# A change to a kernel

A Trainium2 kernel in Tile. Each change is traced through the code before it is run; then its result is given, and at the end why.

## The inputs

From the reference program:

~~~python
D_MODEL = 2048
BATCH = 1
SEQ = 256
DEPTH = 2
MEM_LEN = 256
N_BRANCH = 4
BRANCH_W = 1024
POOL_GROUPS = 4
POOL_WINDOWS = (2, 4, 8, 16)
POOL_GW = BRANCH_W // POOL_GROUPS
MLA_HEADS = 8
Q_LORA = 512
KV_LORA = 512
QK_NOPE = 128
QK_ROPE = 64
QK_HEAD = QK_NOPE + QK_ROPE
V_HEAD = 128
ROPE_THETA = 10000.0
CONV_W = 3
XATTN_HEADS = 4
XATTN_HEAD_DIM = BRANCH_W // XATTN_HEADS
Q_BLOCK = 128
EPS = 1e-6
IN_SPLITS = (BRANCH_W, BRANCH_W, Q_LORA, KV_LORA, QK_ROPE, BRANCH_W, BRANCH_W, BRANCH_W, BRANCH_W, BRANCH_W, BRANCH_W, BRANCH_W, N_BRANCH * D_MODEL)
N_IN = 9 * BRANCH_W + Q_LORA + KV_LORA + QK_ROPE + N_BRANCH * D_MODEL
kernel_name = 'hybrid_gated_pool_mla_conv_memxattn'
_drawn_inputs = setup_inputs
def setup_inputs(seed: int = 0) -> dict:
    key = jax.random.key(seed)
    ks = jax.random.split(key, 24)
    f32 = jnp.float32
    def nrm(k, shape, scale):
        return jax.random.normal(k, shape, f32) * scale
    def gain(k, shape):
        return 1.0 + 0.02 * jax.random.normal(k, shape, f32)
    offs = jax.random.randint(ks[2], (BATCH, 1), 0, 4096, dtype=jnp.int32)
    positions = offs + jnp.arange(SEQ, dtype=jnp.int32)[None, :]
    return {
        'x': nrm(ks[0], (BATCH, SEQ, D_MODEL), 1.0),
        'mem': nrm(ks[1], (BATCH, MEM_LEN, D_MODEL), 1.0),
        'positions': positions,
        'norm_g': gain(ks[3], (DEPTH, D_MODEL)),
        'w_in': nrm(ks[4], (DEPTH, D_MODEL, N_IN), D_MODEL ** -0.5),
        'gate_b': nrm(ks[5], (DEPTH, N_BRANCH * D_MODEL), 0.02),
        'pool_w': nrm(ks[6], (DEPTH, POOL_GROUPS, POOL_GW, POOL_GW), POOL_GW ** -0.5),
        'pool_scale': gain(ks[7], (DEPTH, BRANCH_W)),
        'q_a_norm_g': gain(ks[8], (DEPTH, Q_LORA)),
        'kv_a_norm_g': gain(ks[9], (DEPTH, KV_LORA)),
        'w_uq': nrm(ks[10], (DEPTH, Q_LORA, MLA_HEADS * QK_HEAD), Q_LORA ** -0.5),
        'w_ukv': nrm(ks[11], (DEPTH, KV_LORA, MLA_HEADS * (QK_NOPE + V_HEAD)), KV_LORA ** -0.5),
        'mla_q_norm_g': gain(ks[12], (DEPTH, QK_HEAD)),
        'mla_k_norm_g': gain(ks[13], (DEPTH, QK_HEAD)),
        'conv_w': nrm(ks[14], (DEPTH, CONV_W, BRANCH_W), CONV_W ** -0.5),
        'mem_norm_g': gain(ks[15], (DEPTH, D_MODEL)),
        'w_mem_kv': nrm(ks[16], (DEPTH, D_MODEL, 2 * BRANCH_W), D_MODEL ** -0.5),
        'xattn_q_norm_g': gain(ks[17], (DEPTH, XATTN_HEAD_DIM)),
        'xattn_k_norm_g': gain(ks[18], (DEPTH, XATTN_HEAD_DIM)),
        'w_branch': nrm(ks[19], (DEPTH, N_BRANCH, BRANCH_W, D_MODEL), BRANCH_W ** -0.5),
        'w_out': nrm(ks[20], (DEPTH, D_MODEL, D_MODEL), D_MODEL ** -0.5),
    }
def setup_inputs(seed=0):
    import zlib
    import numpy as np
    out = dict(_drawn_inputs(seed))
    spreads = {}
    factors = {'gate_b': 8.0,
     'pool_scale': 7.44,
     'q_a_norm_g': 8.0,
     'kv_a_norm_g': 8.0,
     'mla_q_norm_g': 8.0,
     'mla_k_norm_g': 8.0,
     'mem_norm_g': 8.0,
     'xattn_q_norm_g': 8.0,
     'xattn_k_norm_g': 8.0}
    for name, (base, spread) in spreads.items():
        noise = np.random.default_rng([zlib.crc32(name.encode()), seed]).standard_normal(out[name].shape)
        drawn = base * np.exp(spread * noise) if base else spread * noise
        out[name] = __import__('jax').numpy.asarray(drawn.astype(out[name].dtype))
    for name, factor in factors.items():
        out[name] = (out[name] * factor).astype(out[name].dtype)
    return out
~~~

## The kernel

This version passes the check below. Parts that the changes do not touch are left out, as marked.

~~~python
import math
from contextlib import ExitStack
import numpy as np
import concourse.bass as bass
import concourse.tile as tile
from concourse import mybir
from concourse._compat import with_exitstack
F32 = mybir.dt.float32
F32R = mybir.dt.float32r
I32 = mybir.dt.int32
AF = mybir.ActivationFunctionType
ALU = mybir.AluOpType
AX = mybir.AxisListType
P = 128
CK = 2
D = 2048
S = 256
DEPTH = 2
KT = D // P
EPS = 1e-6
WINDOWS = (2, 4, 8, 16)
OFF = {
# ... lines 23 to 25 left out
VEC_ROWS = {
# ... lines 27 to 29 left out
NVEC = 76
# ... lines 31 to 33 left out
BRANCH_OF = {"pool": 0, "mla": 1, "conv": 2, "mem": 3}
def shape_consts():
    c = np.zeros((P, NCONST), np.float32)
    c[:, C_ID : C_ID + P] = np.eye(P, dtype=np.float32)
    q = np.arange(P)[:, None]
    k = np.arange(P)[None, :]
    diag = np.where(k <= q, 0.0, -1e30).astype(np.float32)
    c[:, C_MASK : C_MASK + P] = diag
    c[:, C_MASK + 2 * P : C_MASK + 3 * P] = diag
    t = np.arange(16)
    for g, w in enumerate(WINDOWS):
        c[:, C_FIX + 16 * g : C_FIX + 16 * (g + 1)] = (w / np.minimum(t + 1, w)).astype(np.float32)
# ... lines 46 to 51 stand in the diff
        num = 2 ** (e + 60)
        two_pi = 6283185307179586476925286766559005768394338798750211641949889
        frac = (num * 10**60 // two_pi) % 2**60
        f = frac / 2.0**60
        if f > 0.5:
            f -= 1.0
        hi = round(f * 4096) / 4096.0
        parts.append((hi, f - hi))
# ... lines 60 to 68 stand in the diff
    cp = ctx.enter_context(tc.tile_pool(name="cp", bufs=1))
# ... lines 70 to 76 stand in the diff
    uid = [0]
    def nm(s):
# ... lines 79 to 85 stand in the diff
        return msp.tile([P, 512], F32, tag="ms", name=nm("ms"))
    def small(n, s="sm"):
        return sp.tile([P, n], F32, tag=f"s{n}", name=nm(s), bufs=12)
    def t2(s):
        return tp.tile([P, 512], F32, tag="t2", name=nm(s), bufs=8)
    def opnd():
        return op.tile([P, 2, 2, S], F32R, tag="op", name=nm("op"))
    cst = cp.tile([P, NCONST], F32, name="cst")
    nc.scalar.dma_start(cst, consts)
# ... lines 95 to 127 stand in the diff
        return v.rearrange("(o n) -> o n", o=1).broadcast_to([P, v.shape[0]])
    def gcol(vec, name, i):
        c = VEC_ROWS[name][0] + i
        return vec["gt"][:, c : c + 1]
    def rsqrt_mean(ss, n, inv_d):
        w = sp.tile([P, 5, n], F32, tag=f"rs{n}", name=nm("rs"), bufs=12)
        v, y, a, sh, y2 = (w[:, i, :] for i in range(5))
        V.tensor_scalar(v, ss, inv_d, EPS, ALU.mult, ALU.add)
        V.tensor_scalar(sh.bitcast(I32), v.bitcast(I32), 1, None, ALU.logical_shift_right)
        V.tensor_scalar(y.bitcast(I32), sh.bitcast(I32), -1.0, float(0x5F3759DF), ALU.mult, ALU.add)
        for _ in range(3):
            V.scalar_tensor_tensor(a, y, -0.5, y, ALU.mult, ALU.mult)
            V.tensor_tensor(a, a, v, ALU.mult)
            V.scalar_tensor_tensor(y2, a, 1.5, y, ALU.add, ALU.mult)
            y, y2 = y2, y
        return y
    def sumsq(dst, src, width):
        j = t2("junk")
# ... lines 146 to 152 stand in the diff
        pool = [t2("rt") for _ in range(6)]
        used = [0]
        def w64(s):
            i = used[0]
# ... lines 157 to 161 left out
        def rint(src, scale):
            r = w64("ri")
            V.tensor_scalar(r, src, scale, None, ALU.mult)
            r2 = w64("ri")
# ... lines 166 to 169 left out
        parts = turn_parts()
        s_hi = cp.tile([P, 2, 32], F32, name="s_hi")
        s_lo = cp.tile([P, 2, 32], F32, name="s_lo")
        for n, i in enumerate((2, 1, 0)):
# ... lines 174 to 177 left out
            hi, lo = parts[i]
# ... lines 179 to 203 left out
    def rope(dst, src, nh, tabs):
        w = t2("rp")
        m1, m2 = (w[:, 256 * i : 256 * i + 128 * nh].rearrange("p (t h a b) -> p t h a b", t=2, h=nh, a=2) for i in range(2))
        for t in range(2):
            shp = [P, nh, 2, 32]
            c = tabs["cos"][:, t : t + 1, :].unsqueeze(1).broadcast_to(shp)
            s = tabs["sin"][:, t : t + 1, :].unsqueeze(1).broadcast_to(shp)
            s4 = src[t].rearrange("p h (a b) -> p h a b", a=2)
            V.tensor_tensor(m1[:, t], s4, c, ALU.mult)
            V.tensor_tensor(m2[:, t], s4, s, ALU.mult)
# ... lines 214 to 236 stand in the diff
                    hh = o[:, kk % 2, 0, t * P : (t + 1) * P]
                    hl = o[:, kk % 2, 1, t * P : (t + 1) * P]
                    T.matmul(ps[:, t, :n], hh, hi[:, k, :], start=kk == 0, stop=False)
                    T.matmul(ps[:, t, :n], hh, lo[:, k, :], start=False, stop=False)
                    T.matmul(ps[:, t, :n], hl, hi[:, k, :], start=False, stop=kk == kt - 1)
        return ps
# ... lines 243 to 257 stand in the diff
        V.tensor_tensor(dst, ps[:, :, :S], tmp, ALU.add)
    def split(o, src):
        A.copy(o[:, :, 0, :], src)
        V.tensor_tensor(o[:, :, 1, :], src, o[:, :, 0, :].bitcast(F32), ALU.subtract)
    def transposed_operands(src, gname, vec, ntile):
        outs = []
        for f0 in range(0, ntile, 2):
            ps = ms()
            pv = ps.rearrange("p (j s) -> p j s", j=2)
# ... lines 267 to 270 left out
            if gname is None:
                split(o, pv)
            else:
                for j in range(2):
                    g = gcol(vec, gname, f0 + j)
                    A.activation(o[:, j, 0, :], pv[:, j, :], AF.Copy, scale=g)
                    V.scalar_tensor_tensor(
                        o[:, j, 1, :], pv[:, j, :], g, o[:, j, 0, :].bitcast(F32), ALU.mult, ALU.subtract
# ... lines 279 to 341 stand in the diff
                for i in range(2):
                    for t in range(2):
# ... lines 344 to 355 stand in the diff
            A.activation(sg, z[:, sl, :], AF.Sigmoid)
            V.tensor_tensor(z[:, sl, :], z[:, sl, :], sg, ALU.mult)
        return z
    def softmax_rows(src, dst, spans, r, nr):
        n = len(spans)
        w = small(4 * n, "smx").rearrange("p (i n) -> p i n", i=4)
        mx, nb, sm, rec = (w[:, i, :] for i in range(4))
        for i, (a, b) in enumerate(spans):
            V.tensor_reduce(mx[:, i : i + 1], src[:, a:b], AX.X, ALU.max)
        V.scalar_tensor_tensor(nb, mx, -1.0, r, ALU.mult, ALU.mult)
        for i, (a, b) in enumerate(spans):
            A.activation(
                dst[:, a:b], src[:, a:b], AF.Exp, bias=nb[:, i : i + 1], scale=r[:, i : i + 1], accum_out=sm[:, i : i + 1]
            )
# ... lines 370 to 382 stand in the diff
                A.activation(sq, q[:, sl, :], AF.Square)
                pr = ms()
                for t in range(2):
                    for n in range(2):
                        T.matmul(
                            pr[:, t : t + 1], sq[:, n, t * P : (t + 1) * P], ones, start=n == 0, stop=n == 1
                        )
                r = rsqrt_mean(pr[:, :2], 2, 1.0 / 256)
                r2 = cp.tile([P, 2], F32, tag="rq", name=nm("rq"), bufs=4)
                V.tensor_scalar(r2, r, 1.0 / 16, None, ALU.mult)
                rq.append(r2)
                for n in range(2):
                    V.tensor_scalar(q[:, 2 * i + n, :], q[:, 2 * i + n, :], vec["gx"][:, n : n + 1], None, ALU.mult)
            xq.append(q)
        return xq, rq
    def xattn_heads(xq, rq, kT, vv):
        for hd in range(4):
            q = xq[hd // 2]
            f0 = 2 * (hd % 2)
            ps = ms()
            for t in range(2):
                for n in range(2):
                    T.matmul(
                        ps[:, t * S : (t + 1) * S], q[:, f0 + n, t * P : (t + 1) * P], kT[:, 2 * hd + n, :],
                        start=n == 0, stop=n == 1,
                    )
            pb = tp.tile([P, 512], F32, tag="pb", name=nm("pb"), bufs=2)
# ... lines 410 to 427 left out
    def gated_out(parts_a, parts_b):
        outs = []
        for a, b in zip(parts_a, parts_b):
            for i in range(2):
                sl = slice(2 * i, 2 * i + 2)
                V.tensor_tensor(a[:, sl, :], a[:, sl, :], b[:, sl, :], ALU.mult)
                o = opnd()
                split(o, a[:, sl, :])
# ... lines 436 to 442 stand in the diff
        r = rsqrt_mean(ss, 2, 1.0 / 512)
        cq = t4("cqn")[:, :1024].rearrange("p (t c) -> p t c", t=2)
# ... lines 445 to 453 stand in the diff
        for t in range(2):
            sumsq(ss[:, t : t + 1], ck[:, t, :512], 512)
            sumsq(kss[:, t : t + 1], ck[:, t, 512:], 64)
        r = rsqrt_mean(ss, 2, 1.0 / 512)
        for t in range(2):
            V.tensor_scalar(ck[:, t, :512], ck[:, t, :512], r[:, t : t + 1], None, ALU.mult)
        ckT = transposed_operands(ck, "kv_a_norm_g", vec, 4)
        krg = t2("krg")[:, :128].rearrange("p (t c) -> p t c", t=2)
        for t in range(2):
            V.tensor_tensor(krg[:, t, :], ck[:, t, 512:], vec["gk"][:, P:], ALU.mult)
# ... lines 464 to 505 stand in the diff
                T.transpose(pt[:, h, t * P : (t + 1) * P], qg[:, t, h, :P], ident)
        A.copy(qT, pt)
        pt = ms().rearrange("p (j s) -> p j s", j=2)
        for h in range(2):
            for t in range(2):
                T.transpose(pt[:, h, t * P : (t + 1) * P], kn[:, t, h, :], ident)
        V.tensor_copy(kT, pt)
        pt = ms().rearrange("p (j s) -> p j s", j=2)
        for i in range(2):
# ... lines 515 to 520 stand in the diff
            rs = slice(64 * h, 64 * (h + 1))
            for t in range(2):
                o = ps[:, 0:P] if t == 0 else ps[:, P : 3 * P]
                nk = P * (t + 1)
                T.matmul(o, qT[:, h, t * P : (t + 1) * P], kT[:, h, :nk], start=True, stop=False)
                T.matmul(o, rT[rs, 0, t * P : (t + 1) * P], rT[rs, 1, :nk], start=False, stop=True)
            sm = tp.tile([P, 512], F32, tag="pb", name=nm("sm"), bufs=2)[:, :384]
# ... lines 528 to 536 left out
            T.matmul(po[:, :S], vt[:, 0, h, :], pT[:, :S], start=True, stop=False)
            T.matmul(po[:, P:S], vt[:, 1, h, :], pT[:, 2 * P : 3 * P], start=False, stop=True)
            yf = t2("yf")[:, :S]
            V.tensor_tensor(yf, po[:, :S], smz[:, (2 * hp + h) % 4, :], ALU.mult)
            A.copy(y[:, h, 0, :], yf)
            V.tensor_tensor(y[:, h, 1, :], yf, y[:, h, 0, :].bitcast(F32), ALU.subtract)
        ys.append(y)
# ... lines 544 to 551 stand in the diff
                nc.gpsimd.memset(v[:, :, :16], 0.0)
                fm_sum(v[:, :, 16:], ps)
                s = v
                sh = 1
                while sh < w:
                    n = t4("ps")[:, :544].rearrange("p (n s) -> p n s", n=2)
                    a = 2 * sh - 1
                    V.tensor_tensor(n[:, :, a:], s[:, :, a:], s[:, :, a - sh : 272 - sh], ALU.add)
                    s = n
                    sh *= 2
                fix = cst[:, C_FIX + 16 * g : C_FIX + 16 * (g + 1)].unsqueeze(1).broadcast_to([P, 2, 16])
                V.tensor_tensor(s[:, :, 16:32], s[:, :, 16:32], fix, ALU.mult)
                V.scalar_tensor_tensor(s[:, :, 16:], s[:, :, 16:], 1.0 / w, v[:, :, 16:], ALU.mult, ALU.subtract)
                o = opnd()
# ... lines 566 to 575 stand in the diff
                for j in range(2):
                    for k in range(2):
                        fm_tile(ps, j, hi, lo, mixed[g], k, 2 * i + k, j * P, k == 0, k == 1)
                y = t2("yp").rearrange("p (n s) -> p n s", n=2)
# ... lines 580 to 584 left out
                o = opnd()
                split(o, y)
                ys.append(o)
        return ys
    def conv_branch(l, vec, h):
# ... lines 590 to 600 stand in the diff
            y = cc
            for n in range(4):
                w = [gcol(vec, "conv_w", 8 * j + 4 * b + n) for j in range(3)]
                V.tensor_scalar(y[:, n, :], u[:, n, 0:S], w[0], None, ALU.mult)
# ... lines 605 to 615 stand in the diff
        bi = BRANCH_OF[branch]
        mT = []
# ... lines 618 to 629 stand in the diff
            else:
                V.tensor_tensor(g, g, pb, ALU.mult)
                V.tensor_tensor(mg, mg, g, ALU.add)
            if last:
# ... lines 634 to 663 stand in the diff
        y_pool = pool_branch(l, vec, h)
        gates(l, h, y_mem, "mem", merged, False, False)
        y_conv = conv_branch(l, vec, h)
# ... lines 667 to 680 stand in the diff
    import concourse.tile as _tile
# ... lines 682 to 695 stand in the diff
    with _tile.TileContext(nc) as tc:
        tile_hybrid_trunk(tc, *args)
    r = _run(nc, [arrays], core_ids=[0])
    got = tuple(r.results[0][f"out_{i}_dram"] for i in range(len(_OUTS)))
    return got[0]
~~~

## The check

Each version is built for the chip and then run in the instruction-level simulator with its race detector on. The run must end, and the outputs must be finite and agree with the reference within bounds. A version can fail by a data race, a semaphore race, a deadlock, NaN or inf, wrong values, a read of memory that it has not written, or a refusal by the build. The simulator fills memory that was never written with NaN and refuses most reads of bytes that still belong to an earlier tile. Tile gives a tile its slot at its first write; tiles of one tag take their slots in the order in which the code first writes them, while other ready work may be reordered; a deadlock over slots is found when the kernel is built.

## Change 1, to the kernel above

~~~diff
--- before.py
+++ after.py
@@ -46,6 +46,35 @@
     c[:, C_INV : C_INV + 32] = (10000.0 ** (-np.arange(0, 64, 2) / 64.0)).astype(np.float32)
     c[:, C_ONE : C_ONE + 2] = 1.0
     return c
+def weight_plan():
+    plan, off = {}, 0
+    def add(name, c0, n, nk, kt):
+        nonlocal off
+        plan[name, c0] = (off, n, nk, kt)
+        off += P * kt * n
+    def fm(name):
+        for b in range(4):
+            add("in", OFF[name] + 256 * b, 256, 4, KT)
+    for e in range(4):
+        add("mem_kv", 512 * e, 512, 2, KT)
+    add("in", OFF["cq"], 512, 2, KT)
+    for b in range(2):
+        add("in", OFF["ckv"] + 288 * b, 288, 2, KT)
+    fm("xq")
+    for hp in range(4):
+        add("uq", 384 * hp, 384, 2, 4)
+        add("ukv", 512 * hp, 512, 2, 4)
+    for name in ("mz", "xz", "pv", "pz", "cc", "cx", "cb", "cz"):
+        fm(name)
+    for b in range(2):
+        add("pool", 512 * b, 256, 4, 4)
+    for bi in range(4):
+        for e in range(4):
+            add("in", OFF["gate"] + bi * D + 512 * e, 512, 2, KT)
+            add(f"br{bi}", 512 * e, 512, 2, 8)
+    for e in range(4):
+        add("out", 512 * e, 512, 2, KT)
+    return plan, off
 def turn_parts():
     parts = []
     for e in (0, 12, 24):
@@ -60,9 +89,7 @@
     return parts
 @with_exitstack
 def tile_hybrid_trunk(
-    ctx: ExitStack, tc: tile.TileContext, x, mem, positions, norm_g, w_in, gate_b, pool_w, pool_scale,
-    q_a_norm_g, kv_a_norm_g, w_uq, w_ukv, mla_q_norm_g, mla_k_norm_g, conv_w, mem_norm_g, w_mem_kv,
-    xattn_q_norm_g, xattn_k_norm_g, w_branch, w_out, consts, out,
+    ctx: ExitStack, tc: tile.TileContext, x, xT, mem, memT, positions, vectors, mla_g, gate_b, weights, consts, out,
 ):
     nc = tc.nc
     V, A, T = nc.vector, nc.scalar, nc.tensor
@@ -70,7 +97,7 @@
     big = ctx.enter_context(tc.tile_pool(name="big", bufs=1))
     wp = ctx.enter_context(tc.tile_pool(name="wp", bufs=1))
     op = ctx.enter_context(tc.tile_pool(name="op", bufs=16))
-    tp = ctx.enter_context(tc.tile_pool(name="tp", bufs=5))
+    tp = ctx.enter_context(tc.tile_pool(name="tp", bufs=7))
     sp = ctx.enter_context(tc.tile_pool(name="sp", bufs=4))
     accp = ctx.enter_context(tc.tile_pool(name="accp", bufs=3, space=bass.MemoryType.PSUM))
     msp = ctx.enter_context(tc.tile_pool(name="msp", bufs=2, space=bass.MemoryType.PSUM))
@@ -79,7 +106,7 @@
         uid[0] += 1
         return f"{s}{uid[0]}"
     def t4(s):
-        return tp.tile([P, 1088], F32, tag="t4", name=nm(s))
+        return tp.tile([P, 1152], F32, tag="t4", name=nm(s))
     def acc():
         return accp.tile([P, 2, 512], F32, tag="acc", name=nm("acc"))
     def ms():
@@ -95,33 +122,20 @@
     ident = cst[:, C_ID : C_ID + P]
     mask = cst[:, C_MASK : C_MASK + 3 * P]
     ones = cst[:, C_ONE : C_ONE + 1]
-    xs = big.tile([P, 2, D], F32, name="xs")
-    xv = x[0].rearrange("(t p) d -> p t d", p=P)
-    for b in range(4):
-        nc.sync.dma_start(xs[:, :, 512 * b : 512 * (b + 1)], xv[:, :, 512 * b : 512 * (b + 1)])
-    vec_aps = {
-        "norm_g": norm_g, "mem_norm_g": mem_norm_g, "pool_scale": pool_scale, "q_a_norm_g": q_a_norm_g,
-        "kv_a_norm_g": kv_a_norm_g, "xattn_q_norm_g": xattn_q_norm_g, "xattn_k_norm_g": xattn_k_norm_g,
-    }
+    plan, _ = weight_plan()
+    x1d = ctx.enter_context(tc.tile_pool(name="dr", bufs=1, space=bass.MemoryType.DRAM)).tile([P, 2, D], F32, name="x1d")
     def load_vectors(l):
-        rows = tp.tile([P, P], F32, tag="vrow", name=nm("vrow"), bufs=1)
-        for name, (r0, n) in VEC_ROWS.items():
-            if name == "conv_w":
-                src = conv_w[l].rearrange("j (r c) -> (j r) c", c=P)
-            else:
-                src = vec_aps[name][l].rearrange("(r c) -> r c", c=P)
-            nc.scalar.dma_start(rows[r0 : r0 + n, :], src)
-        ps = ms()
-        T.transpose(ps[:, :NVEC], rows[:NVEC, :], ident[:NVEC, :NVEC])
         gt = cp.tile([P, NVEC], F32, name=f"gt{l}")
-        V.tensor_copy(gt, ps[:, :NVEC])
+        nc.scalar.dma_start(gt, vectors[l])
+        return gt
+    def derived_vectors(l, gt):
         gx = cp.tile([P, 2], F32, name=f"gx{l}")
         a, b = VEC_ROWS["xattn_q_norm_g"][0], VEC_ROWS["xattn_k_norm_g"][0]
         V.tensor_tensor(gx, gt[:, a : a + 2], gt[:, b : b + 2], ALU.mult)
         gq = cp.tile([P, 192], F32, name=f"gq{l}")
         gk = cp.tile([P, 192], F32, name=f"gk{l}")
-        nc.scalar.dma_start(gq, bcast_rows(mla_q_norm_g[l]))
-        nc.scalar.dma_start(gk, bcast_rows(mla_k_norm_g[l]))
+        nc.gpsimd.dma_start(gq, bcast_rows(mla_g[l, 0]))
+        nc.gpsimd.dma_start(gk, bcast_rows(mla_g[l, 1]))
         V.tensor_tensor(gq[:, :P], gq[:, :P], gk[:, :P], ALU.mult)
         return {"gt": gt, "gx": gx, "gq": gq, "gk": gk}
     def bcast_rows(v):
@@ -146,7 +160,7 @@
         A.activation(j[:, :width], src, AF.Square, accum_out=dst)
     def rope_tables():
         pos = cp.tile([P, 2], I32, name="pos")
-        nc.scalar.dma_start(pos, positions[0].rearrange("(t p) -> p t", p=P), allow_slow_non_contiguous=True)
+        nc.gpsimd.dma_start(pos, positions[0].rearrange("(t p) -> p t", p=P), allow_slow_non_contiguous=True)
         posf = cp.tile([P, 2], F32, name="posf")
         V.tensor_copy(posf, pos)
         tabs = {}
@@ -214,23 +228,22 @@
         d5 = dst.rearrange("p t h (a b) -> p t h a b", a=2)
         V.tensor_tensor(d5[:, :, :, 0, :], m1[:, :, :, 0, :], m2[:, :, :, 1, :], ALU.subtract)
         V.tensor_tensor(d5[:, :, :, 1, :], m1[:, :, :, 1, :], m2[:, :, :, 0, :], ALU.add)
-    def wchunk(src, nk, n):
-        raw = wp.tile([P, CK * 512], F32, tag="raw", name=nm("raw"), bufs=4)
-        hi = wp.tile([P, CK * 512], F32R, tag="hi", name=nm("hi"), bufs=3)
-        lo = wp.tile([P, CK * 512], F32R, tag="lo", name=nm("lo"), bufs=3)
+    def wchunks(l, name, c0):
+        off, n, nk, kt = plan[name, c0]
         m = nk * n
-        dst = raw[:, :m]
-        nc.sync.dma_start(dst.rearrange("p (k n) -> p k n", n=n), src)
-        A.copy(hi[:, :m], raw[:, :m])
-        V.tensor_tensor(lo[:, :m], raw[:, :m], hi[:, :m].bitcast(F32), ALU.subtract)
-        return hi[:, :m].rearrange("p (k n) -> p k n", n=n), lo[:, :m].rearrange("p (k n) -> p k n", n=n)
-    def wload(w2d, k0, nk, c0, n):
-        return wchunk(w2d[k0 * P : (k0 + nk) * P, c0 : c0 + n].rearrange("(k p) n -> p k n", p=P), nk, n)
-    def tm_block(lhs, w2d, c0, n, kt):
+        for k0 in range(0, kt, nk):
+            raw = wp.tile([P, 1024], F32, tag="raw", name=nm("raw"), bufs=4)
+            hi = wp.tile([P, 1024], F32R, tag="hi", name=nm("hi"), bufs=3)
+            lo = wp.tile([P, 1024], F32R, tag="lo", name=nm("lo"), bufs=3)
+            o = off + P * n * k0
+            nc.sync.dma_start(raw[:, :m], weights[l, o : o + P * m].rearrange("(p m) -> p m", p=P))
+            A.copy(hi[:, :m], raw[:, :m])
+            V.tensor_tensor(lo[:, :m], raw[:, :m], hi[:, :m].bitcast(F32), ALU.subtract)
+            yield k0, nk, kt, n, *(w[:, :m].rearrange("p (k n) -> p k n", n=n) for w in (hi, lo))
+    def tm_block(lhs, l, name, c0):
         ps = acc()
-        for k0 in range(0, kt, CK):
-            hi, lo = wload(w2d, k0, CK, c0, n)
-            for k in range(CK):
+        for k0, nk, kt, n, hi, lo in wchunks(l, name, c0):
+            for k in range(nk):
                 kk = k0 + k
                 o = lhs[kk // 2]
                 for t in range(2):
@@ -243,15 +256,14 @@
     def fm_tile(ps, j, hi, lo, o, half, k, n0, first, last):
         T.matmul(ps[:, j, :], hi[:, k, n0 : n0 + P], o[:, half].rearrange("p a s -> p (a s)"), start=first, stop=False)
         T.matmul(ps[:, j, :S], lo[:, k, n0 : n0 + P], o[:, half, 0, :], start=False, stop=last)
-    def fm_block(rhs, w2d, c0, kt):
-        slots = [acc(), acc()]
-        for k0 in range(0, kt, CK):
-            hi, lo = wload(w2d, k0, CK, c0, 512)
-            for nt in range(4):
-                for k in range(CK):
+    def fm_block(rhs, l, name, c0):
+        ps = acc()
+        for k0, nk, kt, n, hi, lo in wchunks(l, name, c0):
+            for j in range(2):
+                for k in range(nk):
                     kk = k0 + k
-                    fm_tile(slots[nt // 2], nt % 2, hi, lo, rhs[kk // 2], kk % 2, k, nt * P, kk == 0, kk == kt - 1)
-        return slots
+                    fm_tile(ps, j, hi, lo, rhs[kk // 2], kk % 2, k, j * P, kk == 0, kk == kt - 1)
+        return ps
     def fm_sum(dst, ps):
         tmp = t2("fmt").rearrange("p (n s) -> p n s", n=2)
         A.copy(tmp, ps[:, :, S:])
@@ -279,63 +291,92 @@
                     )
             outs.append(o)
         return outs
-    def row_rstd(src):
+    def rows_rstd(blocks):
         parts = small(8, "ssp")
-        for b in range(4):
-            for t in range(2):
-                sumsq(parts[:, 4 * t + b : 4 * t + b + 1], src[:, t, 512 * b : 512 * (b + 1)], 512)
+        for b, blk in enumerate(blocks):
+            for t in range(2):
+                sumsq(parts[:, 4 * t + b : 4 * t + b + 1], blk[:, t, :], 512)
         ss = small(2, "ss")
         V.tensor_reduce(ss, parts.rearrange("p (t b) -> p t b", t=2), AX.X, ALU.add)
-        return rsqrt_mean(ss, 2, 1.0 / D)
-    def normed_operands(src, gname, vec, in_place):
-        r = row_rstd(src)
+        r = cp.tile([P, 2], F32, name=nm("rstd"))
+        V.tensor_copy(r, rsqrt_mean(ss, 2, 1.0 / D))
+        return r
+    def load_rows(src, q):
+        sv = src.rearrange("(t p) d -> p t d", p=P)
+        for b in range(4):
+            blk = t4("row")[:, :1024].rearrange("p (t c) -> p t c", t=2)
+            q.dma_start(blk, sv[:, :, 512 * b : 512 * (b + 1)])
+            yield blk
+    def scaled_split(o, j, src, g):
+        A.activation(o[:, j, 0, :], src, AF.Copy, scale=g)
+        V.scalar_tensor_tensor(o[:, j, 1, :], src, g, o[:, j, 0, :].bitcast(F32), ALU.mult, ALU.subtract)
+    def first_operands(vec, r):
+        pr = ms()
+        for t in range(2):
+            T.transpose(pr[:, t * P : (t + 1) * P], r[:, t : t + 1].broadcast_to([P, P]), ident)
+        rb = t2("rb")[:, :S]
+        V.tensor_copy(rb, pr[:, :S])
         outs = []
-        for b in range(4):
-            sl = slice(512 * b, 512 * (b + 1))
-            if in_place:
-                blk = src[:, :, sl]
-            else:
-                blk = t4("nx")[:, :1024].rearrange("p (t c) -> p t c", t=2)
-            V.tensor_scalar(blk[:, 0, :], src[:, 0, sl], r[:, 0:1], None, ALU.mult)
-            A.activation(blk[:, 1, :], src[:, 1, sl], AF.Copy, scale=r[:, 1:2])
+        for f0 in range(0, KT, 4):
+            xt = t4("xt")[:, :1024].rearrange("p (k s) -> p k s", k=4)
+            nc.scalar.dma_start(xt, xT[:, f0 : f0 + 4, :])
+            V.tensor_tensor(xt, xt, rb.unsqueeze(1).broadcast_to([P, 4, S]), ALU.mult)
+            for i in (0, 2):
+                o = opnd()
+                for j in range(2):
+                    scaled_split(o, j, xt[:, i + j, :], gcol(vec, "norm_g", f0 + i + j))
+                outs.append(o)
+        return outs
+    def normed_operands(blocks, vec):
+        r = rows_rstd(blocks)
+        outs = []
+        for b, blk in enumerate(blocks):
+            V.tensor_scalar(blk[:, 0, :], blk[:, 0, :], r[:, 0:1], None, ALU.mult)
+            A.activation(blk[:, 1, :], blk[:, 1, :], AF.Copy, scale=r[:, 1:2])
             for f0 in (0, 2):
-                ps = ms()
-                pv = ps.rearrange("p (j s) -> p j s", j=2)
+                pv = ms().rearrange("p (j s) -> p j s", j=2)
                 for j in range(2):
                     for t in range(2):
                         T.transpose(pv[:, j, t * P : (t + 1) * P], blk[:, t, (f0 + j) * P : (f0 + j + 1) * P], ident)
                 o = opnd()
                 for j in range(2):
-                    g = gcol(vec, gname, 4 * b + f0 + j)
-                    A.activation(o[:, j, 0, :], pv[:, j, :], AF.Copy, scale=g)
-                    V.scalar_tensor_tensor(
-                        o[:, j, 1, :], pv[:, j, :], g, o[:, j, 0, :].bitcast(F32), ALU.mult, ALU.subtract
-                    )
+                    scaled_split(o, j, pv[:, j, :], gcol(vec, "norm_g", 4 * b + f0 + j))
                 outs.append(o)
         return outs
-    def mem_operands(vec):
-        m = big.tile([P, 2, D], F32, tag="mm", name=nm("mem"))
-        mv = mem[0].rearrange("(t p) d -> p t d", p=P)
-        for b in range(2):
-            nc.sync.dma_start(m[:, :, 1024 * b : 1024 * (b + 1)], mv[:, :, 1024 * b : 1024 * (b + 1)])
-        return normed_operands(m, "mem_norm_g", vec, True)
-    def mem_kv(l, memn):
+    def mem_operands(gt):
+        outs = []
+        c0 = VEC_ROWS["mem_norm_g"][0]
+        for f0 in range(0, KT, 2):
+            mt = t2("mt").rearrange("p (k s) -> p k s", k=2)
+            nc.scalar.dma_start(mt, memT[:, f0 : f0 + 2, :])
+            o = opnd()
+            for j in range(2):
+                scaled_split(o, j, mt[:, j, :], gt[:, c0 + f0 + j : c0 + f0 + j + 1])
+            outs.append(o)
+        return outs
+    def mem_kv(l, memn, rmem):
         kv = big.tile([P, 16, S], F32, tag="mm", name=nm("kvm"))
         kT = kv[:, :8, :]
         vv = kv[:, 8:, :].rearrange("p (t c) s -> p t (c s)", t=2)
+        r = rmem() if callable(rmem) else rmem
         for j in range(2):
-            ps = tm_block(memn, w_mem_kv[l], 512 * j, 512, KT)
+            ps = tm_block(memn, l, "mem_kv", 512 * j)
             ss = small(4, "ssk")
+            sc = small(4, "ssc")
             for t in range(2):
                 for h in range(2):
                     sumsq(ss[:, 2 * t + h : 2 * t + h + 1], ps[:, t, 256 * h : 256 * (h + 1)], 256)
-            r = rsqrt_mean(ss, 4, 1.0 / 256)
+                tt = slice(2 * t, 2 * t + 2)
+                V.tensor_scalar(ss[:, tt], ss[:, tt], r[:, t : t + 1], r[:, t : t + 1], ALU.mult, ALU.mult)
+            rk = rsqrt_mean(ss, 4, 1.0 / 256)
             kn = t4("kn")[:, :1024].rearrange("p (t c) -> p t c", t=2)
             for t in range(2):
+                tt = slice(2 * t, 2 * t + 2)
+                V.tensor_scalar(sc[:, tt], rk[:, tt], r[:, t : t + 1], None, ALU.mult)
                 for h in range(2):
                     c = 2 * t + h
                     V.tensor_scalar(
-                        kn[:, t, 256 * h : 256 * (h + 1)], ps[:, t, 256 * h : 256 * (h + 1)], r[:, c : c + 1], None, ALU.mult
+                        kn[:, t, 256 * h : 256 * (h + 1)], ps[:, t, 256 * h : 256 * (h + 1)], sc[:, c : c + 1], None, ALU.mult
                     )
             for f0 in (0, 2):
                 pt = ms().rearrange("p (j s) -> p j s", j=2)
@@ -344,12 +385,14 @@
                         T.transpose(pt[:, i, t * P : (t + 1) * P], kn[:, t, (f0 + i) * P : (f0 + i + 1) * P], ident)
                 A.copy(kT[:, 4 * j + f0 : 4 * j + f0 + 2, :], pt)
         for j in range(2):
-            ps = tm_block(memn, w_mem_kv[l], 1024 + 512 * j, 512, KT)
-            A.copy(vv[:, :, 512 * j : 512 * (j + 1)], ps)
-        return kT, vv
-    def silu_block(slots):
+            ps = tm_block(memn, l, "mem_kv", 1024 + 512 * j)
+            for t in range(2):
+                A.activation(vv[:, t, 512 * j : 512 * (j + 1)], ps[:, t, :], AF.Copy, scale=r[:, t : t + 1])
+        return kT, vv, r
+    def silu_block(h, l, c0):
         z = t4("z")[:, :1024].rearrange("p (n s) -> p n s", n=4)
-        for i, ps in enumerate(slots):
+        for i in range(2):
+            ps = fm_block(h, l, "in", c0 + 256 * i)
             sl = slice(2 * i, 2 * i + 2)
             fm_sum(z[:, sl, :], ps)
             sg = t2("sg").rearrange("p (n s) -> p n s", n=2)
@@ -370,13 +413,13 @@
         V.reciprocal(rec, sm)
         for i, (a, b) in enumerate(spans):
             V.tensor_scalar(dst[:, a:b], dst[:, a:b], rec[:, i : i + 1], None, ALU.mult)
-    def xattn(l, vec, h, kT, vv):
+    def xattn_q(l, vec, h):
         xq = []
         rq = []
         for b in range(2):
-            slots = fm_block(h, w_in[l], OFF["xq"] + 512 * b, KT)
             q = t4("xq")[:, :1024].rearrange("p (n s) -> p n s", n=4)
-            for i, ps in enumerate(slots):
+            for i in range(2):
+                ps = fm_block(h, l, "in", OFF["xq"] + 512 * b + 256 * i)
                 sl = slice(2 * i, 2 * i + 2)
                 fm_sum(q[:, sl, :], ps)
                 sq = t2("sq").rearrange("p (n s) -> p n s", n=2)
@@ -436,7 +479,7 @@
                 outs.append(o)
         return outs
     def latents(l, vec, h, tabs):
-        ps = tm_block(h, w_in[l], OFF["cq"], 512, KT)
+        ps = tm_block(h, l, "in", OFF["cq"])
         ss = small(2, "ssq")
         for t in range(2):
             sumsq(ss[:, t : t + 1], ps[:, t, :], 512)
@@ -445,9 +488,9 @@
         V.tensor_scalar(cq[:, 0, :], ps[:, 0, :], r[:, 0:1], None, ALU.mult)
         A.activation(cq[:, 1, :], ps[:, 1, :], AF.Copy, scale=r[:, 1:2])
         cqT = transposed_operands(cq, "q_a_norm_g", vec, 4)
-        ck = tp.tile([P, 2, 576], F32, tag="ck", name=nm("ck"), bufs=1)
+        ck = t4("ck").rearrange("p (t c) -> p t c", t=2)
         for b in range(2):
-            ps = tm_block(h, w_in[l], OFF["ckv"] + 288 * b, 288, KT)
+            ps = tm_block(h, l, "in", OFF["ckv"] + 288 * b)
             A.copy(ck[:, :, 288 * b : 288 * (b + 1)], ps[:, :, :288])
         ss = small(2, "sskv")
         kss = cp.tile([P, 2], F32, tag="kss", name=nm("kss"), bufs=2)
@@ -464,42 +507,43 @@
         krr = cp.tile([P, 2, 1, 64], F32, tag="krr", name=nm("krr"), bufs=2)
         rope(krr, [krg[:, t : t + 1, :] for t in range(2)], 1, tabs)
         return cqT, ckT, krr, kss
-    def mla_pair(l, vec, hp, cqT, ckT, krr, kss, tabs, smz, ys):
-        psq = tm_block(cqT, w_uq[l], 384 * hp, 384, 4)
-        pskv = tm_block(ckT, w_ukv[l], 512 * hp, 512, 4)
+    def mla_project(l, vec, hp, cqT, ckT, krr, kss, tabs, mw):
+        s = hp % 2
+        qT, kT, rT = (mw[:, 1536 * s + 512 * i : 1536 * s + 512 * (i + 1)].rearrange("p (a b) -> p a b", a=2) for i in range(3))
+        vt = mw[:, 3072 + 512 * s : 3584 + 512 * s].rearrange("p (t h c) -> p t h c", t=2, h=2)
+        psq = tm_block(cqT, l, "uq", 384 * hp)
         ssq = small(4, "ssq4")
         ssk = small(4, "ssk4")
-        for t in range(2):
+        qg = t4("qg")[:, :768].rearrange("p (t h c) -> p t h c", t=2, h=2)
+        kn = t2("kn").rearrange("p (t h c) -> p t h c", t=2, h=2)
+        rr = t2("rr").rearrange("p (i t h c) -> p i t h c", i=2, t=2, h=2)
+        for t in range(2):
+            V.tensor_tensor(
+                qg[:, t], psq[:, t, :384].rearrange("p (h c) -> p h c", h=2),
+                vec["gq"].unsqueeze(1).broadcast_to([P, 2, 192]), ALU.mult,
+            )
             for h in range(2):
                 c = 2 * t + h
-                sumsq(ssk[:, c : c + 1], pskv[:, t, 256 * h : 256 * h + P], P)
                 sumsq(ssq[:, c : c + 1], psq[:, t, 192 * h : 192 * (h + 1)], 192)
-        for t in range(2):
+        pskv = tm_block(ckT, l, "ukv", 512 * hp)
+        for t in range(2):
+            pk = pskv[:, t, :].rearrange("p (h c) -> p h c", h=2)
+            V.tensor_copy(kn[:, t], pk[:, :, :P])
+            A.copy(vt[:, t], pk[:, :, P:])
+            for h in range(2):
+                c = 2 * t + h
+                sumsq(ssk[:, c : c + 1], kn[:, t, h, :], P)
             V.tensor_scalar(ssk[:, 2 * t : 2 * t + 2], ssk[:, 2 * t : 2 * t + 2], kss[:, t : t + 1], None, ALU.add)
         rk = rsqrt_mean(ssk, 4, 1.0 / 192)
         rq = rsqrt_mean(ssq, 4, 1.0 / 192)
         rqs = small(4, "rqs")
         V.tensor_scalar(rqs.rearrange("p (h t) -> p t h", h=2), rq.rearrange("p (t h) -> p t h", t=2), 192 ** -0.5, None, ALU.mult)
-        qg = t4("qg")[:, :768].rearrange("p (t h c) -> p t h c", t=2, h=2)
-        for t in range(2):
-            V.tensor_tensor(
-                qg[:, t], psq[:, t, :384].rearrange("p (h c) -> p h c", h=2),
-                vec["gq"].unsqueeze(1).broadcast_to([P, 2, 192]), ALU.mult,
-            )
-        kk = t4("kk")
-        kn = kk[:, :512].rearrange("p (t h c) -> p t h c", t=2, h=2)
-        vt = kk[:, 512:1024].rearrange("p (t h c) -> p t h c", t=2, h=2)
-        rr = t2("rr").rearrange("p (i t h c) -> p i t h c", i=2, t=2, h=2)
-        for t in range(2):
-            pk = pskv[:, t, :].rearrange("p (h c) -> p h c", h=2)
-            A.copy(vt[:, t], pk[:, :, P:])
+        for t in range(2):
             for h in range(2):
                 c = 2 * t + h
-                V.tensor_scalar(kn[:, t, h, :], pk[:, h, :P], rk[:, c : c + 1], None, ALU.mult)
+                V.tensor_scalar(kn[:, t, h, :], kn[:, t, h, :], rk[:, c : c + 1], None, ALU.mult)
                 V.tensor_scalar(rr[:, 1, t, h, :], krr[:, t, 0, :], rk[:, c : c + 1], None, ALU.mult)
         rope(rr[:, 0], [qg[:, t, :, P:] for t in range(2)], 2, tabs)
-        qkr = tp.tile([P, 3, 2, S], F32, tag="qkr", name=nm("qkr"), bufs=1)
-        qT, kT, rT = (qkr[:, i] for i in range(3))
         pt = ms().rearrange("p (j s) -> p j s", j=2)
         for h in range(2):
             for t in range(2):
@@ -515,6 +559,9 @@
             for t in range(2):
                 T.transpose(pt[:, i, t * P : (t + 1) * P], rr[:, i, t].rearrange("p h c -> p (h c)"), ident)
         A.copy(rT, pt)
+        return qT, kT, rT, vt, rqs
+    def mla_attend(hp, state, smz, ys):
+        qT, kT, rT, vt, rqs = state
         y = opnd()
         for h in range(2):
             ps = ms()
@@ -544,8 +591,8 @@
     def pool_branch(l, vec, h):
         mixed = []
         for b in range(2):
-            slots = fm_block(h, w_in[l], OFF["pv"] + 512 * b, KT)
-            for i, ps in enumerate(slots):
+            for i in range(2):
+                ps = fm_block(h, l, "in", OFF["pv"] + 512 * b + 256 * i)
                 g = 2 * b + i
                 w = WINDOWS[g]
                 v = t4("pv")[:, :544].rearrange("p (n s) -> p n s", n=2)
@@ -566,10 +613,9 @@
                 split(o, s[:, :, 16:])
                 mixed.append(o)
         ys = []
-        pw = pool_w[l].rearrange("g (k p) n -> p (g k) n", p=P)
         for b in range(2):
-            hi, lo = wchunk(pw[:, 4 * b : 4 * b + 4, :], 4, 256)
-            sz = silu_block(fm_block(h, w_in[l], OFF["pz"] + 512 * b, KT))
+            sz = silu_block(h, l, OFF["pz"] + 512 * b)
+            (_, _, _, _, hi, lo), = wchunks(l, "pool", 512 * b)
             for i in range(2):
                 g = 2 * b + i
                 ps = acc()
@@ -590,11 +636,13 @@
         ys = []
         for b in range(2):
             cc = t4("cc")[:, :1024].rearrange("p (n s) -> p n s", n=4)
-            for i, ps in enumerate(fm_block(h, w_in[l], OFF["cc"] + 512 * b, KT)):
+            for i in range(2):
+                ps = fm_block(h, l, "in", OFF["cc"] + 512 * b + 256 * i)
                 fm_sum(cc[:, 2 * i : 2 * i + 2, :], ps)
             u = t4("u")[:, :1032].rearrange("p (n s) -> p n s", n=4)
             nc.gpsimd.memset(u[:, :, :2], 0.0)
-            for i, ps in enumerate(fm_block(h, w_in[l], OFF["cx"] + 512 * b, KT)):
+            for i in range(2):
+                ps = fm_block(h, l, "in", OFF["cx"] + 512 * b + 256 * i)
                 sl = slice(2 * i, 2 * i + 2)
                 fm_sum(u[:, sl, 2:], ps)
                 V.tensor_tensor(u[:, sl, 2:], u[:, sl, 2:], cc[:, sl, :], ALU.mult)
@@ -605,11 +653,12 @@
                 V.scalar_tensor_tensor(y[:, n, :], u[:, n, 1 : S + 1], w[1], y[:, n, :], ALU.mult, ALU.add)
                 V.scalar_tensor_tensor(y[:, n, :], u[:, n, 2 : S + 2], w[2], y[:, n, :], ALU.mult, ALU.add)
             bb = t4("cb")[:, :1024].rearrange("p (n s) -> p n s", n=4)
-            for i, ps in enumerate(fm_block(h, w_in[l], OFF["cb"] + 512 * b, KT)):
+            for i in range(2):
+                ps = fm_block(h, l, "in", OFF["cb"] + 512 * b + 256 * i)
                 sl = slice(2 * i, 2 * i + 2)
                 fm_sum(bb[:, sl, :], ps)
                 V.tensor_tensor(y[:, sl, :], y[:, sl, :], bb[:, sl, :], ALU.mult)
-            sz = silu_block(fm_block(h, w_in[l], OFF["cz"] + 512 * b, KT))
+            sz = silu_block(h, l, OFF["cz"] + 512 * b)
             ys += gated_out([y], [sz])
         return ys
     def gates(l, h, ys, branch, merged, first, last):
@@ -618,12 +667,12 @@
         for e in range(4):
             c0 = bi * D + 512 * e
             gb = tp.tile([P, 512], F32, tag="gb", name=nm("gb"), bufs=2)
-            nc.sync.dma_start(gb, bcast_rows(gate_b[l, c0 : c0 + 512]))
-            pg = tm_block(h, w_in[l], OFF["gate"] + c0, 512, KT)
+            nc.gpsimd.dma_start(gb, bcast_rows(gate_b[l, c0 : c0 + 512]))
+            pg = tm_block(h, l, "in", OFF["gate"] + c0)
             g = t4("g")[:, :1024].rearrange("p (t c) -> p t c", t=2)
             V.tensor_tensor(g, pg, gb.unsqueeze(1).broadcast_to([P, 2, 512]), ALU.add)
             A.activation(g, g, AF.Sigmoid)
-            pb = tm_block(ys, w_branch[l, bi], 512 * e, 512, 8)
+            pb = tm_block(ys, l, f"br{bi}", 512 * e)
             mg = merged[:, :, 512 * e : 512 * (e + 1)]
             if first:
                 V.tensor_tensor(mg, g, pb, ALU.mult)
@@ -634,30 +683,51 @@
                 mT += transposed_operands(mg, None, None, 4)
         return mT
     def out_proj(l, mT):
+        blocks = []
+        xv = x[0].rearrange("(t p) d -> p t d", p=P) if l == 0 else x1d
         for e in range(4):
-            ps = tm_block(mT, w_out[l], 512 * e, 512, KT)
-            xe = xs[:, :, 512 * e : 512 * (e + 1)]
+            sl = slice(512 * e, 512 * (e + 1))
+            xe = t4("xe")[:, :1024].rearrange("p (t c) -> p t c", t=2)
+            nc.gpsimd.dma_start(xe, xv[:, :, sl])
+            ps = tm_block(mT, l, "out", 512 * e)
             V.tensor_tensor(xe, xe, ps, ALU.add)
             if l == DEPTH - 1:
-                nc.sync.dma_start(out[0].rearrange("(t p) d -> p t d", p=P)[:, :, 512 * e : 512 * (e + 1)], xe)
-    vecs = [load_vectors(l) for l in range(DEPTH)]
-    tabs = rope_tables()
-    memn = None
+                nc.sync.dma_start(out[0].rearrange("(t p) d -> p t d", p=P)[:, :, sl], xe)
+            else:
+                nc.gpsimd.dma_start(x1d[:, :, sl], xe)
+            blocks.append(xe)
+        return blocks
+    gts = [load_vectors(l) for l in range(DEPTH)]
+    memn = mem_operands(gts[0])
+    vecs, tabs, h, rmem, blocks = [], None, None, None, None
     for l in range(DEPTH):
+        if l == 0:
+            kT, vv, rmem = mem_kv(l, memn, lambda: rows_rstd(list(load_rows(mem[0], nc.gpsimd))))
+            vecs = [derived_vectors(i, gts[i]) for i in range(DEPTH)]
+            h = first_operands(vecs[0], rows_rstd(list(load_rows(x[0], nc.gpsimd))))
+            tabs = rope_tables()
+        else:
+            h = normed_operands(blocks, vecs[l])
+            kT, vv, rmem = mem_kv(l, memn, rmem)
         vec = vecs[l]
-        h = normed_operands(xs, "norm_g", vec, False)
-        if memn is None:
-            memn = mem_operands(vec)
-        kT, vv = mem_kv(l, memn)
         cqT, ckT, krr, kss = latents(l, vec, h, tabs)
-        xq, rq = xattn(l, vec, h, kT, vv)
-        y_mla = []
-        for half in range(2):
-            smz = silu_block(fm_block(h, w_in[l], OFF["mz"] + 512 * half, KT))
-            for hp in (2 * half, 2 * half + 1):
-                mla_pair(l, vec, hp, cqT, ckT, krr, kss, tabs, smz, y_mla)
+        xq, rq = xattn_q(l, vec, h)
+        mw = big.tile([P, 4096], F32, tag="mm", name=nm("mw"))
+        y_mla, st = [], {}
+        def project(hp):
+            st[hp] = mla_project(l, vec, hp, cqT, ckT, krr, kss, tabs, mw)
+        project(0)
+        project(1)
+        smz = silu_block(h, l, OFF["mz"])
+        mla_attend(0, st[0], smz, y_mla)
+        project(2)
+        mla_attend(1, st[1], smz, y_mla)
+        smz = silu_block(h, l, OFF["mz"] + 512)
+        project(3)
+        mla_attend(2, st[2], smz, y_mla)
+        mla_attend(3, st[3], smz, y_mla)
         o = xattn_heads(xq, rq, kT, vv)
-        sz = [silu_block(fm_block(h, w_in[l], OFF["xz"] + 512 * b, KT)) for b in range(2)]
+        sz = [silu_block(h, l, OFF["xz"] + 512 * b) for b in range(2)]
         y_mem = gated_out(o, sz)
         merged = big.tile([P, 2, D], F32, tag="mm", name=f"merged{l}")
         gates(l, h, y_mla, "mla", merged, True, False)
@@ -667,14 +737,30 @@
         gates(l, h, y_pool, "pool", merged, False, False)
         mT = gates(l, h, y_conv, "conv", merged, False, True)
         if l + 1 < DEPTH:
-            memn = mem_operands(vecs[l + 1])
-        out_proj(l, mT)
-_INS = [
-    "x", "mem", "positions", "norm_g", "w_in", "gate_b", "pool_w", "pool_scale", "q_a_norm_g", "kv_a_norm_g",
-    "w_uq", "w_ukv", "mla_q_norm_g", "mla_k_norm_g", "conv_w", "mem_norm_g", "w_mem_kv", "xattn_q_norm_g",
-    "xattn_k_norm_g", "w_branch", "w_out",
-]
+            memn = mem_operands(gts[l + 1])
+        blocks = out_proj(l, mT)
 _OUTS = [((1, 256, 2048), "float32")]
+def packed_weights(inputs):
+    plan, total = weight_plan()
+    out = np.empty((DEPTH, total), np.float32)
+    for l in range(DEPTH):
+        mats = {
+            "in": inputs["w_in"][l], "mem_kv": inputs["w_mem_kv"][l], "uq": inputs["w_uq"][l], "ukv": inputs["w_ukv"][l],
+            "out": inputs["w_out"][l],
+        }
+        for bi in range(4):
+            mats[f"br{bi}"] = inputs["w_branch"][l, bi]
+        for (name, c0), (off, n, nk, kt) in plan.items():
+            if name == "pool":
+                blk = inputs["pool_w"][l, c0 // 256 : c0 // 256 + 2].reshape(kt * P, n)
+            else:
+                blk = mats[name][:, c0 : c0 + n]
+            blk = blk.reshape(kt // nk, nk, P, n).transpose(0, 2, 1, 3)
+            out[l, off : off + P * kt * n] = blk.reshape(-1)
+    return out
+def packed_vectors(inputs):
+    rows = [np.asarray(inputs[name]).reshape(DEPTH, n, P) for name, (_, n) in VEC_ROWS.items()]
+    return np.ascontiguousarray(np.concatenate(rows, axis=1).transpose(0, 2, 1))
 def kernel(**inputs):
     import numpy as _np
     import concourse.bacc as _bacc
@@ -682,14 +768,20 @@
     from concourse import mybir as _mybir
     from concourse.bass_utils import run_bass_kernel_spmd as _run
     nc = _bacc.Bacc("TRN2", target_bir_lowering=False, num_devices=1)
+    inputs = {k: _np.asarray(v) for k, v in inputs.items()}
+    def columns(a):
+        return a[0].T.reshape(KT, P, S).transpose(1, 0, 2)
+    given = {
+        "x": inputs["x"], "xT": columns(inputs["x"]), "mem": inputs["mem"], "memT": columns(inputs["mem"]),
+        "positions": inputs["positions"], "vectors": packed_vectors(inputs),
+        "mla_g": _np.stack([inputs["mla_q_norm_g"], inputs["mla_k_norm_g"]], axis=1),
+        "gate_b": inputs["gate_b"], "weights": packed_weights(inputs), "consts": shape_consts(),
+    }
     arrays, args = {}, []
-    for name in _INS:
-        a = _np.ascontiguousarray(inputs[name])
+    for name, a in given.items():
+        a = _np.ascontiguousarray(a)
         arrays[f"in_{name}_dram"] = a
         args.append(nc.dram_tensor(f"in_{name}_dram", a.shape, _mybir.dt.from_np(a.dtype), kind="ExternalInput").ap())
-    c = shape_consts()
-    arrays["in_consts_dram"] = c
-    args.append(nc.dram_tensor("in_consts_dram", c.shape, _mybir.dt.from_np(c.dtype), kind="ExternalInput").ap())
     for i, (shape, dtype) in enumerate(_OUTS):
         dt = _mybir.dt.from_np(_np.dtype(dtype))
         args.append(nc.dram_tensor(f"out_{i}_dram", shape, dt, kind="ExternalOutput").ap())
~~~

### Trace

1. Hunks in order.
- `weight_plan`, `packed_weights`, `packed_vectors`: weights are repacked on the host into flat chunks; vectors arrive transposed.
- Signature: new inputs `xT`, `memT`, `vectors`, `mla_g`, `weights`.
- `tp` goes from 5 to 7 bufs; `t4` widens from 1088 to 1152 columns.
- `xs` leaves `big`; DRAM tile `x1d` is added; `load_vectors` is a plain DMA; `gq`, `gk`, `pos`, `gb` move to the GpSimd queue.
- `wchunks` replaces `wchunk`/`wload` (tags `raw`, `hi`, `lo`); `fm_block` uses one `acc` tile for 256 columns.
- `rows_rstd`, `load_rows`, `first_operands`, `normed_operands`, `mem_operands`: tags `t4`, `t2`, `op`, `ms`.
- `mem_kv`: the row rstd is applied after the matmul; `kv` stays on tag `mm`.
- `silu_block`, `xattn_q`, pool, conv: one `fm_block` per 256 columns. `ck` moves to `t4`.
- `mla_pair` splits into `mla_project` and `mla_attend`, with state in `mw`.
- `out_proj`: `xe` on `t4`, spilled to `x1d`.
- Main loop: new order; `mw = big.tile([P, 4096], F32, tag="mm", ...)`.

2. Tag `mm`: the slots. The pool is `tc.tile_pool(name="big", bufs=1)`, printed as unchanged context. Three tiles use the tag per layer, none with a `bufs=` argument:
- `kv = big.tile([P, 16, S], F32, tag="mm", name=nm("kvm"))`, 4096 fp32, 16 KiB per partition;
- `mw = big.tile([P, 4096], F32, tag="mm", name=nm("mw"))`, 16 KiB;
- `merged = big.tile([P, 2, D], F32, tag="mm", ...)`, 16 KiB.

Tiles of one tag share the pool's `bufs` slots, so the tag has one slot. Is one slot a count that the passing code agrees with? There the order for layer 0 was `mem` (read by its transposes, then done), `kvm` (last read in `xattn_heads`), `merged0` (first written in `gates` after `xattn_heads`), then the next `mem`. These lifetimes follow one another, so one slot served.

3. Tag `mm`: layer 0 in the new order.
- First write of `kv`: `A.copy(kT[:, 4 * j + f0 : 4 * j + f0 + 2, :], pt)` at j=0, f0=0. `kv` takes the slot.
- First write of `mw`: `A.copy(vt[:, t], pk[:, :, P:])` in `project(0)`, columns 3072 onward. It needs the slot.
- Last reads of `kv`: `o = xattn_heads(xq, rq, kT, vv)`, whose printed matmul reads `kT[:, 2 * hd + n, :]` for hd = 0..3. The code places this after `mla_attend(3, ...)`.

So `kv` and `mw` are live together in program order. `mw` can be written only after `kv` is released, which needs all four heads of `xattn_heads` to have read it. Can the scheduler move those heads ahead of `project(0)`? Their data inputs `xq`, `rq`, `kT`, `vv` are all made before `mw`, so data alone would allow it. The scratch tags decide, next.

4. Tag `ms` (pool `msp`, bufs=2) across that window. Each head of `xattn_heads` starts with `ps = ms()` and a matmul into it. Tiles of one tag are first written in code order. The `ms` tiles written earlier in the code are:
- `project(0)`: three `pt` tiles, read by `A.copy(qT, pt)`, `V.tensor_copy(kT, pt)`, `A.copy(rT, pt)`. All three destinations are views of `mw`: columns 0:512, 512:1024, 1024:1536.
- `project(1)`: three more, into 1536:3072; then the attends and `project(2)`, `project(3)`.

By hand: the first `pt` takes slot 0 and its reader waits for the `mw` slot. The second `pt` takes slot 1 at best and its reader waits likewise. The third `pt` finds no free slot. The head-0 `ps` of `xattn_heads` comes more than a dozen `ms` tiles later and cannot be written before them.

The cycle: `mw` waits for the release of `kv`; `kv` waits for the head matmuls; these wait for an `ms` slot; both `ms` slots wait for copies into `mw`. Tag `pb` (bufs=2) closes the same loop: `mla_attend` writes `sm` on `pb` from scores that read `qT`, `kT`, `rT` in `mw`, and `xattn_heads` writes its `pb` tile later in code order. No reordering breaks this. It is a deadlock over slots, found at build.

5. Packing. A block is reshaped `(kt // nk, nk, P, n)` and transposed to chunk, p, k, n. A chunk holds P·nk·n values; chunk k0 starts at `off + P * n * k0`. For `mem_kv`, k0=14: offset 128·512·14, length 128·1024, ending at 128·512·16, the block size. m is 1024, 576 or 768, never above 1024. Keys: `ckv + 288*b`, `xq + 512*b + 256*i`, `gate + bi*D + 512*e`, `("pool", 512*b)` are all in the plan. Pool b=1 takes groups `512 // 256 = 2` to 4, and index `2 * i + k` picks group i, row tile k. The layouts agree.

6. `fm_block` banks. `ps[:, j, :]` is 512 fp32, one bank per j. Bank j gets `start` only at kk=0, and the `lo` matmul adds onto `:S` of the same bank. The Trainium skill, PSUM — Partial Sum Buffer, states that the first-matmul flag clears the bits of its own bank only, so j=1 leaves j=0's group intact.

7. `mem_kv` arithmetic. True k = r·ps, so its sum of squares is r²·ss, which `V.tensor_scalar(ss[:, tt], ss[:, tt], r, r, mult, mult)` forms; `sc = rk·r` scales ps. Both pointer scalars are fp32. `r` lives in `cp` under a unique name and is reused for layer 1, where `mem` is the same. Values match the earlier form.

8. `mw` halves. `project(2)` rewrites s=0 after `mla_attend(0)` in code, and `project(3)` rewrites s=1 after `mla_attend(1)`; Tile tracks those reads. `rqs` is on `s4` with 12 bufs, three tiles per project, which suffices.

9. Remaining places. `first_operands` feeds a zero-step `r[:, t : t + 1].broadcast_to([P, P])` to `T.transpose`; the Trainium skill does not say whether that operand is accepted, so a refusal stays possible, at a line traced before scheduling. `ck` is 1152 = 2·576 columns, exactly `t4`. `x1d` is written in layer 0 before `normed_operands` scales `xe` in place, and read in layer 1. Space: `t4` grows from 21760 to 32256 bytes, while `xs` (16384), `ck` (4608), `qkr` (6144) and `vrow` (512) go; the net falls. Tag `op` now sees `memn` (8) before `h` (8) in layer 0, filling the 16 slots until `mem_kv` ends; that does not depend on `h` releasing.

10. Weighing. The `mm` cycle of steps 3 and 4 rests on printed lines and holds on every schedule. The broadcast transpose operand is only a possible refusal. No race or value fault turned up, and none could be met, because the run would not start. The forecast is a deadlock over slots reported at build, with `mw` waiting on `kv`.

Verdict before the run: it deadlocks (chance of passing: 3 in 100).

### Result

The version deadlocked.

~~~text
DeadlockException: Deadlock detected!
Tile gb792_4264 (needed by I-4265, InstDMACopy from kernel.py::670) is waiting for a slot of tag 'gb' of pool 'tp' (bufs=2); all of that tag's slots are held by gb712_3816, gb752_4040.
Tile mw363_2030 (needed by I-2121, InstTensorCopy from kernel.py::532) is waiting for a slot of tag 'mm' of pool 'big' (bufs=1); all of that tag's slots are held by kvm17_144.
Tile acc433_2360 (needed by I-2367, InstMatmult from kernel.py::257) is waiting for a slot of tag 'acc' of pool 'accp' (bufs=3); all of that tag's slots are held by acc380_2083, acc398_2195, acc414_2247.
Tile hi444_2428 (needed by I-2431, InstTensorCopy from kernel.py::240) is waiting for a slot of tag 'hi' of pool 'wp' (bufs=3); all of that tag's slots are held by hi435_2362, hi438_2384, hi441_2406.
Tile raw458_2522 (needed by I-2525, InstDMACopy from kernel.py::239) is waiting for a slot of tag 'raw' of pool 'wp' (bufs=4); all of that tag's slots are held by raw443_2427, raw449_2456, raw452_2478, raw455_2500.
If the tiles on a line above must be live at the same time, raise bufs= for their tag or give some of them another tag.
  line 788, in kernel: with _tile.TileContext(nc) as tc:
~~~

## Trying a fix

Steps 2 to 4 found it: mw363_2030 waits for the one slot of 'mm', bufs=1, held by kvm17_144, whose last readers sit behind copies into mw. The gb, acc, hi and raw lines fit a backlog behind that wait. mw needs a slot apart from kv.

~~~diff
--- before.py
+++ after.py
@@ -713,5 +713,5 @@
         cqT, ckT, krr, kss = latents(l, vec, h, tabs)
         xq, rq = xattn_q(l, vec, h)
-        mw = big.tile([P, 4096], F32, tag="mm", name=nm("mw"))
+        mw = big.tile([P, 4096], F32, tag="mw", name=nm("mw"))
         y_mla, st = [], {}
         def project(hp):
~~~

With its own tag, mw no longer waits for kv; kv and merged still follow one another on 'mm'. The slot adds 16384 bytes, while the change had freed 17152 net of wider t4, so the total stays about 768 bytes below the passing kernel, less a few small rstd tiles. The main risk is a hidden second fault, in another tag or in the x1d path, but the op, t4 and acc counts appear to suffice. Chance of passing: 86 in 100.

The patched version passed the check.

The run confirms that a separate slot for `mw` removes the deadlock and that the check finds no further fault; the patched version was not run on a chip. The patch cures the fault and adds no order. It gives up 16384 bytes per partition and no part of the change. The pass shows that the version fits, but not the forecast's margin of 768 bytes. The printed code shows no other tile to mend.

## Why change 1 failed

The deciding rule is the check's: tiles of one tag are first written in code order. The `ps = ms()` of `xattn_heads` follows the `ps = ms()` of `mla_attend`, whose matmuls read `qT` and `kT` in `mw`, so the last reads of `kv` cannot move ahead of the first write of `mw`.

Before the change, `mem`, `kv` and `merged` used the slot one after another, and the attention state lived in `qkr` and `kk`, on other tags.

On a chip. The build stops while the instructions are being ordered, so no program exists and nothing reaches a chip.

The trace in hindsight. Steps 2 to 4 decided it, and the message confirms their pair of tiles.

Step 4's "The third `pt` finds no free slot" is unconfirmed, since the message lists neither `ms` nor `pb` as waiting. Its `pb` loop rested partly on left-out lines of `mla_attend` and `xattn_heads`.

Step 9's doubt over `r[:, t : t + 1].broadcast_to([P, P])` in `T.transpose` is settled for the check: the patched version keeps that line and passed. The packing, the `fm_block` banks and the `mem_kv` scaling of steps 5 to 7 also stand unchanged in it, and its outputs agreed with the reference within bounds.

To carry over. When a change adds a tile to an existing tag, list each tile's first write and last read in code order and compare the number live at once with the tag's `bufs`. If more are live at once than the tag has slots, check whether a data dependency or the order of another shared tag holds the older tile's last reader behind the new tile's first write.
